# A change to a kernel

A Trainium2 kernel in raw Bass. Each change is traced through the code before it is run; then its result is given, and at the end why.

## The inputs

From the reference program:

~~~python
D_MODEL = 1024
BATCH = 1
SEQ = 1024
DEPTH = 2
GRID_W = 64
CTX_LEN = 256
ROPE_THETA = 10000.0
Q_BLOCK = 128
EPS = 1e-6
HALF_WIDTH = D_MODEL // 2
A_HEAD_DIM = 64
A_HEADS = HALF_WIDTH // A_HEAD_DIM
A_KV_HEADS = 2
A_WIDTH = A_HEADS * A_HEAD_DIM
A_KV_WIDTH = A_KV_HEADS * A_HEAD_DIM
B_HEAD_DIM = 128
B_HEADS = HALF_WIDTH // B_HEAD_DIM
B_WIDTH = B_HEADS * B_HEAD_DIM
B_CONV = 3
B_CHUNK = 128
IN_EVEN = A_WIDTH + 2 * A_KV_WIDTH + 4 * B_WIDTH + 4 * B_HEADS
MIX_EVEN = A_WIDTH + B_WIDTH
C_HEAD_DIM = 64
C_V_DIM = 2 * C_HEAD_DIM
C_HEADS = HALF_WIDTH // C_V_DIM
C_WIDTH = C_HEADS * C_V_DIM
D_HEADS = 4
D_Q_LORA = 256
D_KV_LORA = 128
D_NOPE = 64
D_ROPE = 32
D_V_DIM = HALF_WIDTH // D_HEADS
D_WIDTH = D_HEADS * D_V_DIM
IN_ODD = 3 * C_WIDTH + D_Q_LORA + D_KV_LORA + D_ROPE
MIX_ODD = C_WIDTH + D_WIDTH
N_EXPERTS = 32
N_GROUPS = 4
TOP_K = 2
D_EXPERT = 512
MOE_BLOCK = 128
kernel_name = "hybrid_gqa_mlstm_diffattn_mla_moe_prefix_dit"
~~~

The reference program's inputs, by name, type and shape:

~~~text
x: float32 [1, 1024, 1024]
c: float32 [1, 1024]
ctx: float32 [1, 256, 1024]
c_ctx: float32 [1024]
w_ada: float32 [2, 1024, 6144]
b_ada: float32 [2, 6144]
g_mix: float32 [2, 1024]
g_ffn: float32 [2, 1024]
e_w_in: float32 [1, 1024, 2832]
e_w_out: float32 [1, 1024, 1024]
e_g_q: float32 [1, 64]
e_g_k: float32 [1, 64]
e_conv_w: float32 [1, 3, 1024]
e_conv_b: float32 [1, 1024]
e_b_gates: float32 [1, 16]
e_g_h: float32 [1, 512]
o_w_in: float32 [1, 1024, 1952]
o_w_out: float32 [1, 1024, 1024]
o_g_qc: float32 [1, 64]
o_g_kc: float32 [1, 64]
o_lam: float32 [1, 4, 64]
o_g_sub: float32 [1, 128]
o_g_cq: float32 [1, 256]
o_w_uq: float32 [1, 256, 384]
o_g_ckv: float32 [1, 128]
o_w_ukv: float32 [1, 128, 768]
o_g_qd: float32 [1, 96]
o_g_kd: float32 [1, 96]
w_router: float32 [1024, 32]
b_router: float32 [32]
w1: float32 [2, 32, 1024, 512]
w3: float32 [2, 32, 1024, 512]
w2: float32 [2, 32, 512, 1024]
~~~

## The kernel

This version passes the check below. Parts that the changes do not touch are left out, as marked.

~~~python
import math
from contextlib import ExitStack
import numpy as np
import concourse.bass as bass
from concourse import mybir
F32 = mybir.dt.float32
I32 = mybir.dt.int32
U32 = mybir.dt.uint32
F32R = mybir.dt.float32r
ALU = mybir.AluOpType
ACT = mybir.ActivationFunctionType
AX = mybir.AxisListType
P = 128
D = 1024
KD = D // P
# ... lines 16 to 90 left out
        mm = pe.matmul(ps[:, (at + m) * 2:(at + m) * 2 + 2], row[:, m * P:(m + 1) * P], L.pick[:, :], start=True, stop=True)
# ... lines 92 to 104 left out
def modulation(nc, g, A, L):
    with nc.cleanup_on_exit():
# ... lines 107 to 123 left out
        with nc.Block() as block:
# ... lines 125 to 144 left out
            def _(pe):
                pe.wait_ge(const_in, 16)
                pe.wait_ge(vec_in, 16 * 7)
                pe.transpose(ps_cols[:, 0:COLS_A], rows_a[:, :], g.ident[0:COLS_A, 0:COLS_A])
                pe.transpose(ps_cols[:, 128:128 + COLS_B], rows_b[:, :], g.ident[0:COLS_B, 0:COLS_B]).then_inc(turned, 1)
# ... lines 150 to 163 left out
            def _(act):
                act.wait_ge(c.sem, 3)
                act.activation(th[:, :], g.cols[:, 0:2 * KD], ACT.Tanh, scale=0.5).then_inc(tanh_done, 1)
                for q in range(EARLY):
# ... lines 168 to 170 left out
                    act.copy(mrow[:, q % 2, :], ps_mod[:, q % 2, :]).then_inc(row_out, 1)
# ... lines 172 to 176 left out
            def _(dve):
# ... lines 178 to 181 left out
                dve.tensor_tensor(L.pick[:, :], g.ident[:, 0:2], g.ident[:, 32:34], ALU.add).then_inc(*c.up())
                dve.wait_ge(*c.now())
                dve.tensor_tensor(L.pick[:, :], L.pick[:, :], g.ident[:, 64:66], ALU.add).then_inc(*c.up())
                dve.wait_ge(*c.now())
                dve.tensor_tensor(L.pick[:, :], L.pick[:, :], g.ident[:, 96:98], ALU.add).then_inc(picked, 1)
# ... lines 187 to 245 left out
def even_project(nc, g, A, L):
    QK = AW + AKW
    Z0, V0 = W_Z, W_V
    with nc.cleanup_on_exit():
        w, x = L.w, L.x
        hT = nc.alloc_sbuf_tensor("hT", [P, 2, KD, P], F32)
        S = Shared()
        qk = nc.alloc_sbuf_tensor("qk", [P, QK], F32)
        S.sq = nc.alloc_sbuf_tensor("sq", [P, QK], F32)
        S.nrm = nc.alloc_sbuf_tensor("nrm", [P, QK], F32)
        qkr = S.sq
        S.ra = nc.alloc_sbuf_tensor("ra", [P, AH + AKV, AD // 2], F32)
        S.rb = nc.alloc_sbuf_tensor("rb", [P, AH + AKV, AD // 2], F32)
        vo = nc.alloc_sbuf_tensor("vo", [P, 2 * BW], F32)
        S.ss = nc.alloc_sbuf_tensor("hn_ss", [P, 16], F32)
        S.r = nc.alloc_sbuf_tensor("hn_r", [P, 16], F32)
        S.s1 = nc.alloc_sbuf_tensor("hn_s1", [P, 16], F32)
        S.s2 = nc.alloc_sbuf_tensor("hn_s2", [P, 16], F32)
# ... lines 264 to 278 left out
        with nc.Block() as block:
# ... lines 280 to 296 left out
            def _(pe):
                pe.sem_inc(qt_done, 1)
                def transposes(i, h):
# ... lines 300 to 303 left out
                    for half in range(2):
                        for k in range(4 * half, 4 * half + 4):
                            mm = pe.transpose(ps_ab[:, h, half, (k % 4) * P:(k % 4) * P + P], x[:, h, k * P:(k + 1) * P], g.ident)
                        mm.then_inc(t_done, 1)
                def rows(i, h, groups):
                    pe.wait_ge(h_act, i * 2 + h + 1)
                    pe.wait_ge(h_dve, i * 2 + h + 1)
                    for n in groups:
# ... lines 312 to 318 left out
                        for k in range(KD):
                            mm = pe.matmul(ps_r[:, n, 0:cols[1] - cols[0]], hT[:, h, k, :], w[:, k, cols[0]:cols[1]],
                                           start=k == 0, stop=k == KD - 1)
                        mm.then_inc(r_done, 1)
                def channels(i, h):
                    if place_of(i, h)[0]:
                        pe.wait_ge(L.w_in[2], 16)
                    for half in range(2):
                        for cc in range(4 * half, 4 * half + 4):
                            for k in range(KD):
                                mm = pe.matmul(ps_ab[:, h, half, (cc % 4) * P:(cc % 4) * P + P], w[:, k, Z0 + cc * P:Z0 + (cc + 1) * P],
                                               hT[:, h, k, :], start=k == 0, stop=k == KD - 1)
                        mm.then_inc(z_done, 1)
                def turn_qk(i, h):
# ... lines 333 to 337 left out
                    for j in range(4):
                        pe.transpose(ps_ab[:, h, 0, j * P:(j + 1) * P], qkr[:, j * P:(j + 1) * P], g.ident)
                    pe.transpose(ps_ab[:, h, 1, 0:P], qkr[:, AW:AW + P], g.ident).then_inc(qt_done, 1)
# ... lines 341 to 354 left out
            def _(act):
                act.sem_inc(r_act, 3)
# ... lines 357 to 363 left out
                def modulate(i, h):
                    act.wait_ge(t_done, i * 4 + 2 * h + 1)
                    for k in range(4):
                        gain, shift = modulation_of(g, 0, i, h, k)
                        m = act.activation(hT[:, h, k, :], ps_ab[:, h, 0, k * P:(k + 1) * P], ACT.Identity, scale=gain, bias=shift)
                    m.then_inc(h_act, 1)
                def rows_out(i, h):
                    act.wait_ge(r_done, i * 8 + 4 * h + 1)
                    act.wait_ge(qk_ready, i * 2 + h + 1)
                    act.copy(qk[:, 0:AW].rearrange("p (h k d) -> p k h d", k=AKV, d=AD),
                             ps_r[:, 0, :].rearrange("p (k h d) -> p k h d", k=AKV, d=AD)).then_inc(r_act, 1)
                def v_out(i, h):
                    act.wait_ge(r_done, i * 8 + 4 * h + 3)
                    act.wait_ge(vo_out, i * 32 + 16 * h + 16)
                    act.copy(vo[:, 0:BW], ps_r[:, 2, :]).then_inc(r_act, 1)
# ... lines 379 to 383 left out
                def channels_out(i, h):
                    act.wait_ge(z_done, i * 4 + 2 * h + 1)
                    act.copy(L.zT[:, 0:4, bass.ds(i * 256 + h * P, P)],
                             ps_ab[:, h, 0, :].rearrange("p (a n) -> p a n", n=P)).then_inc(z_act, 1)
                def q_out(i, h):
                    act.wait_ge(qt_done, i * 2 + h + 2)
                    act.copy(L.qT[:, :, bass.ds(i * 256 + h * P, P)],
                             ps_ab[:, h, 0, :].rearrange("p (a n) -> p a n", n=P)).then_inc(qt_act, 1)
                act.sem_inc(vo_out, 16)
                act.sem_inc(qk_ready, 1)
# ... lines 394 to 405 left out
                act.sem_inc(x_sq, 2)
# ... lines 407 to 411 left out
            def _(dve):
                dve.sem_inc(r_dve, 1)
# ... lines 414 to 419 left out
                def modulate(i, h):
                    dve.wait_ge(t_done, i * 4 + 2 * h + 2)
                    for k in range(4, 8):
                        gain, shift = modulation_of(g, 0, i, h, k)
                        m = dve.tensor_scalar(hT[:, h, k, :], ps_ab[:, h, 1, (k - 4) * P:(k - 3) * P], gain, shift, ALU.mult, ALU.add)
# ... lines 425 to 431 left out
                def norm_rope(i, h):
# ... lines 433 to 441 left out
                    dve.sem_inc(qk_ready, 1)
# ... lines 443 to 460 left out
                dve.sem_inc(xh_ready, 2)
# ... lines 462 to 467 left out
def even_mlstm(nc, g, A, L):
# ... lines 469 to 471 left out
    with nc.cleanup_on_exit():
# ... lines 473 to 528 left out
        with nc.Block() as block:
# ... lines 530 to 558 left out
            def _(pool):
# ... lines 560 to 563 left out
                pool.sem_inc(staged, 20)
# ... lines 565 to 585 left out
            def _(pe):
                pe.sem_inc(c_done, 4)
# ... lines 588 to 601 left out
                pe.transpose(ps_k[:, 1, 0:P], a_col, g.ident).then_inc(gp, 1)
                pe.wait_ge(gd, 2)
                pe.transpose(ps_k[0:1, 0, P:2 * P], m_col[:, 0:1], g.ident).then_inc(gp, 1)
                product(1)
                pe.wait_ge(gd, 3)
                pe.matmul(ps_n[:, 1, 0:1], m_row[0:1, 2, :], g.ident[0:1, 0:1], start=True, stop=True).then_inc(gp, 1)
                turn(0)
                pe.wait_ge(gd, 6)
                pe.transpose(ps_k[:, 1, P:2 * P], mx_row, g.ident).then_inc(gp, 1)
                pe.wait_ge(ga, 2)
                pe.transpose(ps_k[:, 0, 2 * P:3 * P], g_row, g.ident)
                pe.transpose(ps_k[:, 0, 3 * P:4 * P], ai_row, g.ident).then_inc(gp, 1)
                pe.wait_ge(gd, 8)
                pe.matmul(ps_s[:, 0, 0:P], g.ident[:, P - 1:P].to_broadcast([P, P]), ai_col, start=True, stop=True)
                pe.matmul(ps_s[:, 1, 0:P], g.ident[:, 0:1].to_broadcast([P, P]), ai_col, start=True, stop=True).then_inc(gp, 1)
# ... lines 617 to 626 left out
                def keys(u, b):
                    pe.wait_ge(kg_ready, u + 2)
                    for h in range(BH):
                        mm = pe.transpose(ps_k[:, 0, h * P:(h + 1) * P], ks[:, b, h, :], g.ident)
# ... lines 631 to 656 left out
            def _(act):
                act.sem_inc(w_ready, 4)
                act.sem_inc(kg_ready, 2)
                def ada_out(n):
# ... lines 661 to 663 left out
                    act.copy(mrow[:, n % 2, :], ps_c[:, n % 2, :]).then_inc(ada_row, 1)
# ... lines 665 to 699 left out
            def _(dve):
# ... lines 701 to 736 left out
                dve.sem_inc(gd, 1)
# ... lines 738 to 746 left out
                dve.sem_inc(gd, 1)
# ... lines 748 to 757 left out
                dve.sem_inc(tabs_ready, 1)
                def convolve(i, par):
# ... lines 760 to 773 left out
                    dve.sem_inc(conv_out, 1)
# ... lines 775 to 787 left out
                dve.sem_inc(z_ready, 1)
                dve.sem_inc(sw_ready, 2)
                dve.sem_inc(n_done, 2)
                dve.sem_inc(h_out, 2)
                dve.sem_inc(c_out, 4)
# ... lines 793 to 836 left out
def even_attend(nc, g, A, L):
# ... lines 838 to 872 left out
    with nc.cleanup_on_exit():
# ... lines 874 to 881 left out
        ps_t = nc.alloc_psum_tensor("ea_ps_t", [P, 2, 512], F32)
# ... lines 883 to 893 left out
        with nc.Block() as block:
            @block.tensor
            def _(pe):
# ... lines 897 to 906 left out
                def turn(n, i):
# ... lines 908 to 913 left out
                    for m in range(4):
                        kt, kv = 2 * i + m // 2, m % 2
                        mm = pe.transpose(ps_t[:, group % 2, m * P:(m + 1) * P], sx[n % 3][:, kv, kt * P:(kt + 1) * P], g.ident)
                    mm.then_inc(t_done, 1)
                def spread(t):
# ... lines 919 to 921 left out
                    for j in range(NJ):
                        for kv in range(AKV):
                            mm = pe.matmul(ps_t[AD * kv:AD * kv + AD, group % 2, j * P:(j + 1) * P],
                                           inv[:, t % 2, kv * NJ + j:kv * NJ + j + 1].to_broadcast([P, AD]), g.ident, start=True, stop=True)
# ... lines 926 to 957 left out
            def _(act):
# ... lines 959 to 967 left out
                def turn_out(n, i):
# ... lines 969 to 975 left out
                    act.copy(pT[:, t % 2, 2 * i:2 * i + 2, :, j * P:(j + 1) * P],
                             ps_t[:, group % 2, :].rearrange("p (k v q) -> p k v q", k=2, v=AKV)).then_inc(t_act, 1)
                def spread_out(t):
# ... lines 979 to 981 left out
                    act.copy(rb[:, t % 2, :], ps_t[:, r_group[t] % 2, :]).then_inc(t_act, 1)
# ... lines 983 to 993 left out
            def _(dve):
# ... lines 995 to 1011 left out
                def turn_out(n, i):
# ... lines 1013 to 1017 left out
                    dve.tensor_copy(pT[:, t % 2, 2 * i:2 * i + 2, :, j * P:(j + 1) * P],
                                    ps_t[:, group % 2, :].rearrange("p (k v q) -> p k v q", k=2, v=AKV)).then_inc(t_dve, 1)
# ... lines 1020 to 1046 left out
def broadcast_rows(pe, g, ps, col, done):
    for k in range(KD):
        mm = pe.matmul(ps[:, k * P:(k + 1) * P], col[:, k:k + 1].to_broadcast([P, P]), g.ident, start=True, stop=True)
    mm.then_inc(done, 1)
def mix_out(nc, g, A, layer, M, R):
# ... lines 1052 to 1063 left out
    with nc.cleanup_on_exit():
# ... lines 1065 to 1093 left out
        with nc.Block() as block:
# ... lines 1095 to 1144 left out
            def _(pe):
# ... lines 1146 to 1154 left out
                def cat(n):
# ... lines 1156 to 1161 left out
                    for half in range(2 - NH, 2):
                        for k in range(4):
                            mm = pe.transpose(ps_c[:, half, k * P:(k + 1) * P], M.halves[half](tile)[:, k * P:(k + 1) * P], g.ident)
# ... lines 1165 to 1178 left out
                def turn_f(n):
# ... lines 1180 to 1182 left out
                    for half in range(2):
                        for k in range(4 * half, 4 * half + 4):
                            mm = pe.transpose(ps_f[:, half, (k % 4) * P:(k % 4) * P + P], f[:, n % 2, k * P:(k + 1) * P], g.ident)
# ... lines 1186 to 1207 left out
            def _(act):
                for n in range(NROW):
                    act.wait_ge(row_mm, n + 1)
                    act.copy(rows[:, n, :], ps_row[n % 2]).then_inc(row_out, 1)
                def cat_out(n):
                    if n > 1:
                        act.wait_ge(o_done, n - 1)
                    for half in range(2 - NH, 2):
                        act.wait_ge(c_done, NH * n + half + NH - 1)
                        act.copy(cT[:, n % 2, 4 * half:4 * half + 4, :], ps_c[:, half, :].rearrange("p (k t) -> p k t", t=P)).then_inc(c_act, 1)
                def f_out(n):
                    if n:
                        act.wait_ge(r_done, n)
                    for half in range(2):
                        act.wait_ge(f_done, 2 * n + half + 1)
                        act.copy(fT[:, 4 * half:4 * half + 4, :], ps_f[:, half, :].rearrange("p (k t) -> p k t", t=P)).then_inc(f_act, 1)
# ... lines 1224 to 1243 left out
            def _(dve):
# ... lines 1245 to 1247 left out
                for a, b in groups:
# ... lines 1249 to 1258 left out
                    dve.sem_inc(stats, 1)
# ... lines 1260 to 1299 left out
def odd_front(nc, g, A, L, R):
# ... lines 1301 to 1308 left out
    with nc.cleanup_on_exit():
# ... lines 1310 to 1313 left out
        hT = L.scratch[:, 4 * D:6 * D].rearrange("p (b k t) -> p b k t", b=2, t=P)
# ... lines 1315 to 1330 left out
        ps_x = nc.alloc_psum_tensor("of_ps_x", [P, 2, 512], F32)
        bank = {"q": 0, "k": 1, "v": 2, "l": 3}
# ... lines 1333 to 1342 left out
        with nc.Block() as block:
# ... lines 1344 to 1389 left out
            def _(pe):
                for n, (kind, ps) in enumerate(((1, ps_a), (0, ps_x))):
                    broadcast_rows(pe, g, ps[:, :, :].rearrange("p a n -> p (a n)"), g.mod[:, V_G2 * KD:V_G2 * KD + KD, kind], row_mm)
                def turn_x(n):
                    pe.wait_ge(xh_ready, n + 1)
                    if n:
                        pe.wait_ge(h_ready, n)
                        pe.wait_ge(zt_out, n)
                    else:
                        pe.wait_ge(row_out, 2)
                    if n > 1:
                        pe.wait_ge(qt_out, n - 1)
                    for k in range(KD):
                        mm = pe.transpose(ps_a[:, k // 4, (k % 4) * P:(k % 4 + 1) * P], y[:, 0, k * P:(k + 1) * P], g.ident)
                    mm.then_inc(t_done, 1)
                def rows(n, m):
# ... lines 1406 to 1415 left out
                    for k in range(KD):
                        mm = pe.matmul(ps_r[:, bank[m], 0:b - a], hT[:, n % 2, k, :], w[:, k, a:b], start=k == 0, stop=k == KD - 1)
                    mm.then_inc(done[m], 1)
                def turn_qk(n):
                    pe.wait_ge(qkr_ready, n + 1)
                    pe.wait_ge(h_ready, min(n + 2, NT))
                    for half in range(0 if lat(n) else 1, 2):
                        for j in range(4):
                            mm = pe.transpose(ps_a[:, half, j * P:(j + 1) * P], qkr[:, half * CW + j * P:half * CW + (j + 1) * P], g.ident)
                    mm.then_inc(qt_done, 1)
                def turn_lat(n):
# ... lines 1427 to 1430 left out
                    for half in range(0 if lat(n) else 1, 2):
                        for j in range(4):
                            mm = pe.transpose(ps_x[:, half, j * P:(j + 1) * P], qkr2[:, half * DH + j, :], g.ident)
                    mm.then_inc(lt_done, 1)
                def turn_z(n):
# ... lines 1436 to 1438 left out
                    for k in range(0 if lat(n) else 2, 3):
                        mm = pe.transpose(ps_a[:, 0, k * P:(k + 1) * P], zl[:, k * P:(k + 1) * P], g.ident)
                    mm.then_inc(zt_done, 1)
                def up(n):
# ... lines 1443 to 1452 left out
                    for half, ps in enumerate((ps_r[:, bank["k"], 0:KV], ps_x[:, 0, 0:KV])):
                        mm = pe.matmul(ps, zT[:, 2, :], wukv[:, half * KV:(half + 1) * KV], start=True, stop=True)
                    mm.then_inc(u_done, 1)
                turn_x(0)
                for n in range(NT):
# ... lines 1458 to 1467 left out
                    if n + 1 < NT:
                        turn_x(n + 1)
# ... lines 1470 to 1473 left out
            def _(act):
                act.wait_ge(row_mm, 1)
                act.copy(ctx_row, ps_a[:, :, :]).then_inc(row_out, 1)
                act.wait_ge(row_mm, 2)
                act.copy(row, ps_x[:, :, :].rearrange("p a n -> p (a n)")).then_inc(row_out, 1)
# ... lines 1479 to 1484 left out
                def modulate(n):
# ... lines 1486 to 1489 left out
                    for k in range(KD):
                        m = act.activation(hT[:, n % 2, k, :], ps_a[:, k // 4, (k % 4) * P:(k % 4 + 1) * P], ACT.Identity,
                                           scale=g.gain[:, 1, 0, k:k + 1, kind], bias=g.mod[:, 48 + V_SH1 * KD + k:48 + V_SH1 * KD + k + 1, kind])
                    m.then_inc(h_ready, 1)
                def latent_out(n):
# ... lines 1495 to 1499 left out
                    act.copy(zl[:, :], ps_r[:, bank["l"], 0:LZ + DR])
                    act.activation(zj[:, 0:DQL], ps_r[:, bank["l"], 0:DQL], ACT.Square, accum_out=zs[:, 0:1])
                    act.activation(zj[:, DQL:LZ], ps_r[:, bank["l"], DQL:LZ], ACT.Square, accum_out=zs[:, 1:2]).then_inc(out["l"], 1)
                def k_out(n):
# ... lines 1504 to 1506 left out
                    act.copy(qk[:, CW:], ps_r[:, bank["k"], :]).then_inc(out["k"], 1)
                def q_out(n):
                    if lat(n):
                        act.wait_ge(done["q"], lats(n + 1))
                        act.copy(qk[:, 0:CW], ps_r[:, bank["q"], :]).then_inc(out["q"], 1)
# ... lines 1512 to 1517 left out
                def v_out(n):
# ... lines 1519 to 1521 left out
                    act.copy(vst[:, 0:CW], ps_r[:, bank["v"], :]).then_inc(out["v"], 1)
                def turned_qk(n):
                    act.wait_ge(qt_done, n + 1)
                    if lat(n):
                        act.copy(L.qcT[:, :, (n - NTC) * P:(n - NTC + 1) * P], ps_a[:, 0, :].rearrange("p (a n) -> p a n", n=P))
                    act.copy(L.kcT[:, :, n * P:(n + 1) * P], ps_a[:, 1, :].rearrange("p (a n) -> p a n", n=P)).then_inc(qt_out, 1)
                def turned_lat(n):
                    act.wait_ge(lt_done, n + 1)
                    if lat(n):
                        act.copy(L.qdT[:, :, (n - NTC) * P:(n - NTC + 1) * P], ps_x[:, 0, :].rearrange("p (a n) -> p a n", n=P))
                    act.copy(L.kdT[:, :, n * P:(n + 1) * P], ps_x[:, 1, :].rearrange("p (a n) -> p a n", n=P)).then_inc(lt_out, 1)
                def turned_z(n):
# ... lines 1534 to 1537 left out
                    act.copy(zT[:, a:, :], ps_a[:, 0, a * P:3 * P].rearrange("p (k t) -> p k t", t=P)).then_inc(zt_out, 1)
                def up_out(n):
# ... lines 1540 to 1544 left out
                    if lat(n):
                        act.copy(qk2[:, 0:DH, :], ps_r[:, bank["l"], 0:QW].rearrange("p (n d) -> p n d", d=DK))
                    for half, ps in enumerate((ps_r[:, bank["k"], 0:KV], ps_x[:, 0, 0:KV])):
                        kv = ps.rearrange("p (n d) -> p n d", d=DN + DV)
                        act.copy(qk2[:, DH + 2 * half:DH + 2 * half + 2, 0:DN], kv[:, :, 0:DN])
                        act.copy(vst[:, CW + half * 2 * DV:CW + (half + 1) * 2 * DV].rearrange("p (n d) -> p n d", d=DV), kv[:, :, DN:])
                    act.copy(qk2[:, DH:, DN:DK], zl[:, LZ:].unsqueeze(1).to_broadcast([P, DH, DR])).then_inc(u_out, 1)
# ... lines 1552 to 1586 left out
            def _(dve):
# ... lines 1588 to 1644 left out
                def heads_out(n):
# ... lines 1646 to 1659 left out
                    dve.sem_inc(qkr_ready, 1)
                def latent_heads_out(n):
# ... lines 1662 to 1675 left out
                    dve.sem_inc(lr_ready, 1)
# ... lines 1677 to 1699 left out
def odd_attend(nc, g, A, L):
# ... lines 1701 to 1716 left out
    with nc.cleanup_on_exit():
# ... lines 1718 to 1723 left out
        ps_t = nc.alloc_psum_tensor("oa_ps_t", [P, 2, 512], F32)
# ... lines 1725 to 1729 left out
        with nc.Block() as block:
# ... lines 1731 to 1736 left out
            def _(pe):
# ... lines 1738 to 1749 left out
                def turn(J, gi):
# ... lines 1751 to 1759 left out
                    for at, kt in enumerate(GROUPS[gi]):
                        mm = pe.transpose(ps_t[:, group % 2, at * P:(at + 1) * P], sx[:, n % 3, m, kt * P:(kt + 1) * P], g.ident)
# ... lines 1762 to 1793 left out
            def _(act):
# ... lines 1795 to 1798 left out
                def turn_out(J, gi):
# ... lines 1800 to 1803 left out
                    act.copy(pT[:, J % 3, kts[0] * P:(kts[-1] + 1) * P], ps_t[:, (NG_ * J + gi) % 2, 0:len(kts) * P]).then_inc(t_out, 1)
# ... lines 1805 to 1879 left out
def route(nc, g, A, layer, R, nt, block):
# ... lines 1881 to 1897 left out
    half, base = sb("half", NE), sb("base", NE)
# ... lines 1899 to 1903 left out
    ps_a = R.ps_u[:, 0, :]
    ps_b = R.ps_u[:, 1, :]
    ps_c = R.ps_y[:, 0, :]
    ps_d = R.ps_y[:, 1, :]
    ps_l = R.ps_l[:, :]
    c = Count(nc, tag + "dve_step")
    R.tabled, R.listed, R.ada_done = s("tabled"), s("listed"), s("ada_done")
# ... lines 1911 to 1914 left out
    ps_mod = (R.ps_g[:, :], R.ps_x[:, :])
# ... lines 1916 to 1931 left out
    def _(act):
        for n in range(len(chunks)):
# ... lines 1934 to 1936 left out
            act.copy(mrow[:, n % 2, :], ps_mod[n % 2]).then_inc(ada_row, 1)
# ... lines 1938 to 1949 left out
    def _(pe):
# ... lines 1951 to 1955 left out
        def turn(n):
            pe.wait_ge(ada_row, n + 1)
            ada_turn(pe, g, R.ps_t[:, :], 4 * n, mrow[:, n % 2, :], ada_turned)
# ... lines 1959 to 1965 left out
        pe.matmul(ps_d[:, 0:NE], spread2[0:NE, :], g.ident[0:NE, 0:NE], start=True, stop=True).then_inc(base_in, 1)
# ... lines 1967 to 1971 left out
        for a in range(2 * nt):
            if a % PIECE == 0:
                pe.wait_ge(low_in, a // PIECE + 1)
            mm = pe.matmul(ps_l[:, 0:LISTW], low[:, a * P:(a + 1) * P], high[:, a * LISTW:(a + 1) * LISTW], start=a == 0, stop=a == 2 * nt - 1)
# ... lines 1976 to 1980 left out
    def _(dve):
# ... lines 1982 to 2022 left out
        dve.tensor_tensor(diag[0:NE, :], code[0:NE, :], g.ident[0:NE, 0:NE], ALU.mult).then_inc(*c.up())
# ... lines 2024 to 2052 left out
        dve.sem_inc(ranked, 1)
# ... lines 2054 to 2093 left out
        dve.sem_inc(R.tabled, 1)
        for t in range(1, nt):
            own()
            dve.tensor_tensor(sel[:, t * NE:(t + 1) * NE], sel[:, (t - 1) * NE:t * NE], ps_b[:, (t - 1) * NE:t * NE], ALU.add).then_inc(*c.up())
        own()
        dve.tensor_tensor(key[:, 0:n], key[:, 0:n], sel[:, 0:n], ALU.add).then_inc(*c.up())
        dve.wait_ge(base_in, 1)
        own()
        dve.scalar_tensor_tensor(out=te(key), in0=ps_d[:, 0:NE].unsqueeze(1).to_broadcast([P, nt, NE]), scalar=2048.0, in1=te(key),
                                 op0=ALU.mult, op1=ALU.add).then_inc(*c.up())
        pl = place[:, :].rearrange("p (t k) -> p t k", k=2)
        for k, one in enumerate((one1, one2)):
            own()
            dve.tensor_tensor(te(one), te(one), te(key), ALU.mult).then_inc(*c.up())
            own()
            dve.tensor_reduce(pl[:, :, k], te(one), AX.X, ALU.add).then_inc(*c.up())
        own()
        dve.tensor_copy(place_i[:, :], place[:, :]).then_inc(*c.up())
        own()
        dve.tensor_scalar(lo[:, :], place_i[:, :], 2047, None, ALU.bitwise_and).then_inc(*c.up())
        dve.tensor_scalar(hi[:, :], place_i[:, :], 11, None, ALU.logical_shift_right).then_inc(*c.up())
        own()
        dve.tensor_copy(rank_f[:, :], lo[:, :]).then_inc(*c.up())
        dve.tensor_scalar(lo[:, :], lo[:, :], 6, None, ALU.logical_shift_right).then_inc(*c.up())
        dve.tensor_copy(hi_f[:, :], hi[:, :]).then_inc(*c.up())
        own()
        dve.tensor_copy(sixty_f[:, :], lo[:, :]).then_inc(*c.up())
        dve.tensor_tensor(rank_f[:, :], rank_f[:, :], hi_f[:, :], ALU.add).then_inc(*c.up())
        own()
        dve.scalar_tensor_tensor(out=R.dest[:, 0:2 * nt], in0=sixty_f[:, :], scalar=float(HALF), in1=rank_f[:, :], op0=ALU.mult, op1=ALU.add).then_inc(*c.up())
        own()
        dve.tensor_scalar(lo[:, :], R.dest[:, 0:2 * nt], P - 1, None, ALU.bitwise_and).then_inc(*c.up())
        dve.tensor_scalar(hi[:, :], R.dest[:, 0:2 * nt], 7, None, ALU.logical_shift_right).then_inc(*c.up())
        own()
        dve.tensor_copy(lo_f[:, :], lo[:, :]).then_inc(*c.up())
        dve.tensor_copy(hi_f[:, :], hi[:, :]).then_inc(*c.up())
        own()
        h3 = high[:, :].rearrange("p (a b) -> p a b", b=LISTW)
        dve.tensor_tensor(h3, row_no[:, 0:LISTW].unsqueeze(1).to_broadcast([P, 2 * nt, LISTW]), hi_f[:, :].unsqueeze(2).to_broadcast([P, 2 * nt, LISTW]), ALU.is_equal).then_inc(*c.up())
        own()
        h4 = high[:, :].rearrange("p (t b) -> p t b", b=2 * LISTW)
        dve.tensor_tensor(h4, h4, tok[:, :].unsqueeze(2).to_broadcast([P, nt, 2 * LISTW]), ALU.mult).then_inc(*c.up())
        own()
        for a in range(0, 2 * nt, PIECE):
            w = min(PIECE, 2 * nt - a)
            dve.tensor_tensor(low[:, a * P:(a + w) * P].rearrange("p (a b) -> p a b", b=P), row_no[:, :].unsqueeze(1).to_broadcast([P, w, P]),
                              lo_f[:, a:a + w].unsqueeze(2).to_broadcast([P, w, P]), ALU.is_equal).then_inc(low_in, 1)
        dve.tensor_tensor(gs[:, 2 * nt:3 * nt], gs[:, 0:nt], gs[:, nt:2 * nt], ALU.add).then_inc(*c.up())
        own()
        dve.reciprocal(gs[:, 3 * nt:4 * nt], gs[:, 2 * nt:3 * nt]).then_inc(*c.up())
        own()
        for k in range(2):
            dve.tensor_tensor(R.gate[:, 0:nt, k], gs[:, k * nt:(k + 1) * nt], gs[:, 3 * nt:4 * nt], ALU.mult).then_inc(*c.up())
        dve.wait_ge(list_mm, 1)
        dve.tensor_copy(R.list[:, :], ps_l[:, 0:LISTW]).then_inc(R.listed, 1)
        at = slice(4 * chunks[0], 4 * chunks[-1] + 4)
        dve.wait_ge(ada_turned, len(chunks))
        dve.tensor_tensor(g.mod[:, at, :], R.ps_t[:, 0:8 * len(chunks)].rearrange("p (a w) -> p a w", w=2),
                          g.ba[:, at].unsqueeze(2).to_broadcast([P, 4 * len(chunks), 2]), ALU.add).then_inc(R.ada_done, 1)
        if layer == 0:
            dve.wait_ge(R.ada_done, 1)
            ada_gain(dve, g, 1, 1).then_inc(*c.up())
            own()
def experts_of(sp, R, pair):
    return [sp.value_load(R.perm[0:1, bass.ds(pair * 2 + h, 1)], min_val=0, max_val=NE - 1) for h in range(2)]
def load_chunk(sp, A, layer, R, e, u, c):
    slot = (u * PER_PAIR + c) % RING
    for h in range(2):
        if c < 8:
            name, k2 = ("w1", "w3")[c // 4], c % 4
            src = A[name][layer, bass.ds(e[h], 1), k2 * 256:(k2 + 1) * 256, :].rearrange("o (k p) n -> p (o k) n", p=P)
            dst = R.w[:, slot, h, :].rearrange("p (k n) -> p k n", n=DE)
        else:
            src = A["w2"][layer, bass.ds(e[h], 1), (c - 8) * P:(c - 7) * P, :].rearrange("o p n -> p (o n)")
            dst = R.w[:, slot, h, :]
        sp.dma_start(dst, src).then_inc(R.w_in[slot], 16)
def experts(nc, g, A, layer, M, R, block):
    tag = f"ex{layer}_"
    def s(name):
        return nc.alloc_semaphore(tag + name)
    idx = nc.alloc_sbuf_tensor(tag + "idx", [P, 1], I32)
# ... lines 2175 to 2181 stand in the diff
        s("gate_done"), s("up_done"), s("th_done"), s("th_used"), s("h_ready"), s("h_turned"), s("hT_ready"))
    y_done, y_act, y_dve, y_st = s("y_done"), s("y_act"), s("y_dve"), s("y_st")
    def total_rounds(eng):
        return eng.value_load(R.table[0:1, NPAIR:NPAIR + 1], min_val=NPAIR, max_val=MAXB)
    @block.sync
    def _(sp):
        def last_round(pair):
            entry = sp.value_load(R.table[0:1, pair:pair + 1], min_val=0, max_val=32 * 64 - 1)
            last = entry // 32 + entry % 32 + pair
            return nc.s_assert_within(last, 0, MAXB - 1, skip_runtime_bounds_check_because="MAXB rounds at most")
        for pair in range(1, NPAIR):
            e = experts_of(sp, R, pair)
            for c in range(PER_PAIR):
                q = pair * PER_PAIR + c
                if q < RING:
                    continue
                of, chunk = (q - RING) // PER_PAIR, (q - RING) % PER_PAIR
                if c == 0 or chunk == 0:
                    last = last_round(of)
                sp.wait_ge(w_used, last * PER_PAIR + (chunk + 2))
                load_chunk(sp, A, layer, R, e, pair, c)
        if layer:
            sp.wait_ge(w_used, last * PER_PAIR + (R.x_chunks[-1] + 2))
            for n in range(NTL):
                sp.dma_start(R.x_left[:, n, :], M.x_rows(n)).then_inc(R.x_in, 16)
    @block.gpsimd
    def _(pool):
        def gather(gb):
            pool.tensor_copy(idx[:, 0:1], R.list[:, bass.ds(gb, 1)]).then_inc(idx_done, 1)
            pool.wait_ge(idx_done, gb + 1)
            pool.sem_inc(idx_seen, 1)
            pool.indirect_dma_start(out=xg[:, :], out_offset=None, in_=R.f_dram,
                                    in_offset=bass.IndirectOffsetOnAxis(idx[:, 0:1].bitcast(U32), 0)).then_inc(gathered, 16)
        pool.wait_ge(R.listed, 1)
        gather(0)
        total = total_rounds(pool)
        with pool.Fori(0, total) as gb:
            pool.wait_ge(x_turned, gb * 2 + 2)
            gather(nc.s_assert_within(gb + 1, 1, MAXB, skip_runtime_bounds_check_because="a round more than there are, which nothing reads"))
        pool.wait_ge(gathered, total * 16 + 16)
# ... lines 2222 to 2239 stand in the diff
                mm = pe.transpose(ps_t[:, k * P:(k + 1) * P], hr[:, k * P:(k + 1) * P], g.ident)
            mm.then_inc(h_turned, 1)
        def round_of(pair, gb):
            def take(c):
                q = pair * PER_PAIR + c
                pe.wait_ge(R.w_in[q % RING], (q // RING + 1) * 32)
            def weight(c):
                return R.w[:, (pair * PER_PAIR + c) % RING, :, :]
            def used(mm):
                mm.then_inc(w_used, 1)
            pe.wait_ge(x_act, gb + 1)
            for k in range(KD):
# ... lines 2252 to 2258 stand in the diff
                                   start=k == 0, stop=k == KD - 1)
                    if k % 2 == 0 and h == 0:
                        used(mm)
            mm.then_inc(gate_done, 1)
            for f in range(2):
                for k in range(KD):
                    if k % 2 == 0 and f == 0:
                        take(4 + k // 2)
                    for h in range(2):
                        rows = slice(h * HALF, (h + 1) * HALF)
                        at = (k % 2) * DE + f * 256
                        mm = pe.matmul(ps_u[rows, f, 0:256], xT[:, k, rows], weight(4 + k // 2)[:, h, at:at + 256],
# ... lines 2271 to 2280 stand in the diff
                take(8 + k)
                if k == 0:
                    pe.wait_ge(hT_ready, gb * 2 + 1)
                if k == 2:
                    pe.wait_ge(hT_ready, gb * 2 + 2)
                for half in range(2):
                    for h in range(2):
                        rows = slice(h * HALF, (h + 1) * HALF)
                        mm = pe.matmul(ps_y[rows, half, :], hT[:, k, rows], weight(8 + k)[:, h, half * 512:(half + 1) * 512],
                                       start=k == 0, stop=k == 3)
                        if half == 0 and h == 0:
# ... lines 2292 to 2303 stand in the diff
            entry = pe.value_load(R.table[0:1, pair:pair + 1], min_val=0, max_val=32 * 64 - 1)
            start = nc.s_assert_within(entry // 32, 0, MAXB - NPAIR, skip_runtime_bounds_check_because="MAXB rounds at most, one each for the pairs") + pair
            rounds = nc.s_assert_within(entry % 32 + 1, 1, 32, skip_runtime_bounds_check_because="each pair has a round")
            with pe.Fori(0, rounds) as b:
                round_of(pair, nc.s_assert_within(start + b, 0, MAXB - 1, skip_runtime_bounds_check_because="MAXB rounds at most"))
    @block.scalar
    def _(act):
        act.sem_inc(th_used, 1)
# ... lines 2312 to 2318 stand in the diff
        with act.Fori(0, total) as gb:
            act.wait_ge(gate_done, gb + 1)
            act.wait_ge(th_used, gb + 1)
            act.activation(th[:, :], ps_g[:, :], ACT.Tanh, scale=0.5).then_inc(th_done, 1)
            copy_x(gb + 1)
            act.wait_ge(y_done, gb * 2 + 1)
            act.wait_ge(y_st, gb * 16 + 16)
            act.copy(y[:, 0:512], ps_y[:, 0, :]).then_inc(y_act, 1)
            act.wait_ge(y_act, gb + 2)
            act.wait_ge(y_dve, gb + 2)
            act.dma_start(R.y_dram[bass.ds(gb * P, P), :], y[:, :]).then_inc(y_st, 16)
        act.wait_ge(y_st, total * 16 + 16)
        act.sem_inc(written, 1)
    @block.vector
# ... lines 2333 to 2339 stand in the diff
            dve.wait_ge(th_done, gb + 1)
            dve.scalar_tensor_tensor(out=hr[:, :], in0=th[:, :], scalar=1.0, in1=ps_g[:, :], op0=ALU.add, op1=ALU.mult).then_inc(th_used, 1)
            dve.wait_ge(th_used, gb + 2)
            for f in range(2):
# ... lines 2344 to 2349 stand in the diff
            dve.wait_ge(y_done, gb * 2 + 2)
            dve.wait_ge(y_st, gb * 16 + 16)
            dve.tensor_copy(y[:, 512:1024], ps_y[:, 1, :]).then_inc(y_dve, 1)
def combine(nc, g, A, M, R):
    def s(name):
        return nc.alloc_semaphore("cb_" + name)
    x = R.x_left
    y = R.w[:, 0:NTL, :, :]
    row = R.w[:, NTL, 0, :]
    ps = R.ps_u[:, :, :].rearrange("p a n -> p (a n)")
    row_mm, row_out, y_scaled, x_new, x_st = s("row_mm"), s("row_out"), s("y_scaled"), s("x_new"), s("x_st")
    y_in = [s(f"y_in{n}") for n in range(NTL)]
    c = Count(nc, "cb_dve_step")
    with nc.Block() as block:
        @block.sync
        def _(sp):
            for n in range(NTL):
                sp.wait_ge(x_new, n + 1)
                sp.dma_start(R.final(n), x[:, n, :]).then_inc(x_st, 16)
            sp.wait_ge(x_st, 16 * NTL)
        @block.gpsimd
        def _(pool):
            for n in range(NTL):
                for k in range(2):
                    pool.indirect_dma_start(out=y[:, n, k, :], out_offset=None, in_=R.y_dram,
                                            in_offset=bass.IndirectOffsetOnAxis(R.dest[:, 2 * n + k:2 * n + k + 1].bitcast(U32), 0)).then_inc(y_in[n], 16)
            for n in range(NTL):
                pool.wait_ge(y_in[n], 32)
        @block.tensor
        def _(pe):
            broadcast_rows(pe, g, ps, g.mod[:, 48 + V_G2 * KD:48 + V_G2 * KD + KD, 0], row_mm)
        @block.scalar
        def _(act):
            act.wait_ge(row_mm, 1)
            act.copy(row, ps).then_inc(row_out, 1)
            for n in range(NTL):
                act.wait_ge(y_in[n], 32)
                act.activation(y[:, n, 0, :], y[:, n, 0, :], ACT.Copy, scale=R.gate[:, n, 0:1]).then_inc(y_scaled, 1)
        @block.vector
        def _(dve):
            def own():
                dve.wait_ge(*c.now())
            dve.wait_ge(row_out, 1)
            dve.wait_ge(R.x_in, 16 * NTL)
            for n in range(NTL):
                y0, y1 = y[:, n, 0, :], y[:, n, 1, :]
                dve.wait_ge(y_scaled, n + 1)
                dve.scalar_tensor_tensor(out=y0, in0=y1, scalar=R.gate[:, n, 1:2], in1=y0, op0=ALU.mult, op1=ALU.add).then_inc(*c.up())
                own()
                dve.tensor_tensor(y0, y0, row, ALU.mult).then_inc(*c.up())
                own()
                dve.tensor_tensor(x[:, n, :], x[:, n, :], y0, ALU.add).then_inc(x_new, 1)
def ffn(nc, g, A, layer, M, R, nt, upto):
    with nc.cleanup_on_exit():
        with nc.cleanup_on_exit():
            R.list = nc.alloc_sbuf_tensor(f"list{layer}", [P, LISTW], I32)
            R.table = nc.alloc_sbuf_tensor(f"table{layer}", [P, NPAIR + 1], I32)
            R.perm = nc.alloc_sbuf_tensor(f"perm{layer}", [P, NE], I32)
            R.w = nc.alloc_sbuf_tensor(f"w_ring{layer}", [P, RING, 2, 1024], F32)
            R.work = nc.alloc_sbuf_tensor(f"work{layer}", [P, WORK], F32)
            R.w_in = [nc.alloc_semaphore(f"w_in{q}_{layer}") for q in range(RING)]
            done = NPAIR * PER_PAIR - RING
            R.x_chunks = [q - (NPAIR - 2) * PER_PAIR for q in range(done, done + NTL // 2)]
            at = done % RING
            R.x_left = R.w[:, at:at + NTL // 2, :, :].rearrange("p a h d -> p (a h) d")
            R.x_in = nc.alloc_semaphore(f"x_left_in{layer}")
            R.ps_u = nc.alloc_psum_tensor(f"ps_u{layer}", [P, 2, 512], F32)
            R.ps_y = nc.alloc_psum_tensor(f"ps_y{layer}", [P, 2, 512], F32)
            R.ps_l = nc.alloc_psum_tensor(f"ps_l{layer}", [P, 512], F32)
            R.ps_g, R.ps_x, R.ps_t = (nc.alloc_psum_tensor(f"{n}{layer}", [P, 512], F32) for n in ("ps_g", "ps_x", "ps_t"))
            with nc.Block() as block:
                route(nc, g, A, layer, R, nt, block)
                experts(nc, g, A, layer, M, R, block)
            if upto in (5, 6):
                return
            if layer:
                combine(nc, g, A, M, R)
def build(nc, A, out, upto=99, only=None):
    g = Shared()
    g.x_dram = nc.dram_tensor("x_stream", (T, D), F32, kind="Internal").ap()
    g.consts = nc.alloc_sbuf_tensor("consts_sb", [P, NCONST], F32)
    g.ident = g.consts[:, 0:P]
# ... lines 2432 to 2443 left out
    R = Shared()
    R.f_dram = nc.dram_tensor("f_dram", (T, D), F32, kind="Internal").ap()
    g.y_dram = R.y_dram = nc.dram_tensor("y_dram", (P * MAXB, D), F32, kind="Internal").ap()
    R.dest = nc.alloc_sbuf_tensor("dest", [P, 2 * NT], I32)
    R.gate = nc.alloc_sbuf_tensor("gate", [P, NT, 2], F32)
    g.v_dram = nc.dram_tensor("v_dram", (T, CW + DH * DV), F32, kind="Internal").ap()
    R.scores = nc.alloc_sbuf_tensor("scores", [P, NT, NE], F32)
# ... lines 2451 to 2470 left out
        if only is None or 2 in only:
# ... lines 2472 to 2511 left out
    R.final = lambda t: out[0, t * P:(t + 1) * P, :]
# ... lines 2513 to 2557 left out
~~~

## The check

Each version is built for the chip and then run in the instruction-level simulator with its race detector on. The run must end, and the outputs must be finite and agree with the reference within bounds. A version can fail by a data race, a semaphore race, a deadlock, NaN or inf, wrong values, a read of memory that it has not written, or a refusal by the build. The simulator fills memory that was never written with NaN and refuses most reads of bytes that still belong to an earlier tile. The race detector takes semaphore waits and drains, with what follows from them, as order. Queue order serves between TensorE's matmuls and transposes, except in the row-tile case below; on another engine it does not order a compute instruction's write after an earlier compute instruction's read, whatever the distance. It also counts as data races, when nothing orders them, two engines on one PSUM bank and 32-partition quadrant, reads included; two matmuls from different row tiles of one tiling mode into one bank and quadrant; and two Pool instructions in which different Q7 cores both read or both write the same 16 partitions, the cores being counted from each operand's start partition. A wait on an engine's compute instruction covers its earlier compute instructions. Most reads of SBUF or PSUM bytes last written under another tensor's name are refused, padding included.

## Change 1, to the kernel above

~~~diff
--- before.py
+++ after.py
@@ -2175,7 +2175,8 @@
     xg, th, hr, y = R.work[:, 0:D], R.work[:, 2 * D:2 * D + DE], R.work[:, 2 * D + DE:3 * D], R.work[:, 3 * D + DE:4 * D + DE]
     xT = R.work[:, D:2 * D].rearrange("p (k t) -> p k t", t=P)
     hT = R.work[:, 3 * D:3 * D + DE].rearrange("p (k t) -> p k t", t=P)
-    ps_g, ps_u, ps_x, ps_t, ps_y = R.ps_g, R.ps_u, R.ps_x, R.ps_t, R.ps_y
+    ps_g, ps_u, ps_t, ps_y = R.ps_g, R.ps_u, R.ps_t, R.ps_y
+    ps_x = (R.ps_x[:, :], R.ps_l[:, :])
     w_used, written = s("w_used"), s("written")
     idx_done, idx_seen, gathered, x_turned, x_act, x_dve = s("idx_done"), s("idx_seen"), s("gathered"), s("x_turned"), s("x_act"), s("x_dve")
     gate_done, up_done, th_done, th_used, h_ready, h_turned, hT_ready = (
@@ -2222,18 +2223,14 @@
         pool.sem_inc(idx_seen, 1)
     @block.tensor
     def _(pe):
-        pe.sem_inc(x_dve, 1)
         pe.sem_inc(y_act, 1)
         pe.sem_inc(y_dve, 1)
-        def turn_x(gb, half):
-            if half == 0:
-                pe.wait_ge(gathered, gb * 16 + 16)
-                pe.wait_ge(x_dve, gb + 1)
-            else:
-                pe.wait_ge(x_act, gb + 1)
-            for k in range(4):
-                mm = pe.transpose(ps_x[:, k * P:(k + 1) * P], xg[:, (4 * half + k) * P:(4 * half + k + 1) * P], g.ident)
-            mm.then_inc(x_turned, 1)
+        def turn_x(gb):
+            pe.wait_ge(gathered, gb * 16 + 16)
+            for half in range(2):
+                for k in range(4):
+                    mm = pe.transpose(ps_x[half][:, k * P:(k + 1) * P], xg[:, (4 * half + k) * P:(4 * half + k + 1) * P], g.ident)
+                mm.then_inc(x_turned, 1)
         def turn_h(gb, f):
             pe.wait_ge(h_ready, gb * 2 + f + 1)
             for k in range(2 * f, 2 * f + 2):
@@ -2252,7 +2249,7 @@
                 if k % 2 == 0:
                     take(k // 2)
                 if k == 4:
-                    pe.wait_ge(x_dve, gb + 2)
+                    pe.wait_ge(x_dve, gb + 1)
                 for h in range(2):
                     rows = slice(h * HALF, (h + 1) * HALF)
                     mm = pe.matmul(ps_g[rows, :], xT[:, k, rows], weight(k // 2)[:, h, (k % 2) * DE:(k % 2 + 1) * DE],
@@ -2271,10 +2268,10 @@
                                        start=k == 0, stop=k == KD - 1)
                         if h == 0 and (f == 0 and k == 0 or f == 1 and k % 2 == 0 and k):
                             used(mm)
-                    if f == 1 and k == 3:
-                        turn_h(gb, 0)
                 mm.then_inc(up_done, 1)
-            turn_x(gb + 1, 0)
+            turn_h(gb, 0)
+            turn_x(gb + 1)
+            turn_h(gb, 1)
             pe.wait_ge(y_act, gb + 1)
             pe.wait_ge(y_dve, gb + 1)
             for k in range(4):
@@ -2292,12 +2289,8 @@
                             used(mm)
                     if k == 3:
                         mm.then_inc(y_done, 1)
-                if k == 0:
-                    turn_h(gb, 1)
-                if k == 1:
-                    turn_x(gb + 1, 1)
-        turn_x(0, 0)
-        turn_x(0, 1)
+        pe.wait_ge(R.listed, 1)
+        turn_x(0)
         pe.wait_ge(R.ada_done, 1)
         pe.wait_ge(R.tabled, 1)
         for pair in range(NPAIR):
@@ -2312,7 +2305,7 @@
         act.sem_inc(y_st, 16)
         def copy_x(gb):
             act.wait_ge(x_turned, gb * 2 + 1)
-            act.copy(xT[:, 0:4, :], ps_x[:, :].rearrange("p (k t) -> p k t", t=P)).then_inc(x_act, 1)
+            act.copy(xT[:, 0:4, :], ps_x[0].rearrange("p (k t) -> p k t", t=P)).then_inc(x_act, 1)
         copy_x(0)
         act.wait_ge(R.tabled, 1)
         total = total_rounds(act)
@@ -2333,7 +2326,7 @@
     def _(dve):
         def copy_x(gb):
             dve.wait_ge(x_turned, gb * 2 + 2)
-            dve.tensor_copy(xT[:, 4:8, :], ps_x[:, :].rearrange("p (k t) -> p k t", t=P)).then_inc(x_dve, 1)
+            dve.tensor_copy(xT[:, 4:8, :], ps_x[1].rearrange("p (k t) -> p k t", t=P)).then_inc(x_dve, 1)
         copy_x(0)
         total = total_rounds(dve)
         with dve.Fori(0, total) as gb:
@@ -2344,6 +2337,7 @@
                 cols = slice(f * 256, (f + 1) * 256)
                 dve.wait_ge(up_done, gb * 2 + f + 1)
                 dve.scalar_tensor_tensor(out=hr[:, cols], in0=hr[:, cols], scalar=0.5, in1=ps_u[:, f, 0:256], op0=ALU.mult, op1=ALU.mult).then_inc(h_ready, 1)
+            for f in range(2):
                 dve.wait_ge(h_turned, gb * 2 + f + 1)
                 dve.tensor_copy(hT[:, 2 * f:2 * f + 2, :], ps_t[:, f * 256:(f + 1) * 256].rearrange("p (k t) -> p k t", t=P)).then_inc(hT_ready, 1)
             copy_x(gb + 1)
~~~

### Trace

1. Hunks in order.
 - Names: `ps_x` becomes the pair `(R.ps_x, R.ps_l)`, so half 1 of the turned x moves to the list bank.
 - `turn_x`: loses its half argument and its waits on `x_dve` and `x_act`; the initial `pe.sem_inc(x_dve, 1)` goes.
 - Gate loop: the wait becomes `x_dve, gb + 1`.
 - Up loop: `turn_h(gb, 0)` moves out of f=1, k=3 to after both halves. Then come `turn_x(gb + 1)` and `turn_h(gb, 1)`, all before the down product.
 - Down loop: `turn_h(gb, 1)` and `turn_x(gb+1, 1)` leave it. The prologue becomes `pe.wait_ge(R.listed, 1)` and `turn_x(0)`.
 - Scalar `copy_x` reads `ps_x[0]`; vector `copy_x` reads `ps_x[1]`.
 - Vector: the f loop is split, so both `hr` products come first and both `hT` copies after.

2. New use of `ps_l`. In `route` the TensorE matmul writes `ps_l[:, 0:LISTW]`, and the vector engine reads it with `dve.tensor_copy(R.list[:, :], ps_l[:, 0:LISTW]).then_inc(R.listed, 1)`. Can the first turn hit that read? `pe.wait_ge(R.listed, 1)` stands before `turn_x(0)` and closes it. The transposes fill all 512 columns (four of 128), so the copy `ps_x[1].rearrange(...)` reads only written words. Each of `ps_x` and `ps_l` is [P, 512] F32, that is 2048 bytes, one bank each, and both were already allocated.

3. `R.ps_x` after the route. It serves as `ps_mod[1]`; the scalar engine reads it and increments `ada_row`, and TensorE's `turn(n)` waits `ada_row, n + 1`. The calls of `turn` are among left-out lines. The first write to it already came at this place, and this wait structure is not altered.

4. `x_dve` counts. Without the seed, vector `copy_x(0)` makes it 1. Round 0 waits `gb + 1` = 1 at k=4; round 5 waits 6, which `copy_x(5)` in round 4 gives. The last round waits `total`, also given. The old value gb+2 matched the seed, so the counts agree.

5. Removed waits of `turn_x`. Does `turn_x(gb+1)` overwrite a bank still being read? Bank `R.ps_x` is read by scalar `copy_x(gb)`, which increments `x_act` to gb+1. TensorE waited `x_act, gb + 1` at the round's start. Bank `ps_l` is read by vector `copy_x(gb)`, and `x_dve, gb + 1` was waited at k=4 of the gate loop. Both precede `turn_x(gb+1)`, so each bank is free.

6. The reuse of `xT`. Scalar `copy_x(1)` waits `x_turned` = 3, incremented by transposes issued after all gate and up matmuls of round 0. The Trainium skill's page on TensorE says matmuls start and complete in program order, so those reads of `xT` are over. Vector `copy_x(1)` waits 4, likewise later.

7. The gather. Pool waits `x_turned, gb * 2 + 2` and then gathers gb+1 into `xg`. At gb=0 the value 2 comes from `turn_x(0)`, so `gathered` reaches 32 and TensorE's wait of 16+16 in round 0 is met. In the last round the gather numbered `total` supplies `total*16+16`. No cycle appears here.

8. The `hr` chain. For gb=0 the vector engine waits `up_done` 1, writes `hr[:, 0:256]`, and `h_ready` becomes 1; it then waits `up_done` 2, writes `hr[:, 256:512]`, and `h_ready` becomes 2. TensorE's `turn_h(0, 0)` waits 1 and `turn_h(0, 1)` waits 2. Nothing in the vector engine's first loop waits on the turns, so there is no deadlock.

9. Bank `ps_t`. `turn_h(0, 0)` writes columns 0 to 255 and increments `h_turned` to 1. `turn_h(0, 1)` writes columns 256 to 511 of the same 2 KiB bank, all four quadrants. The vector engine, after `dve.wait_ge(h_turned, gb * 2 + f + 1)` with value 1, reads `ps_t[:, 0:256]`. What keeps the second turn off the bank during that read?

10. The old order: the vector engine did product 0, wait, copy 0 (`hT_ready` 1), product 1 (`h_ready` 2). TensorE's wait for `h_ready` 2 thus covered copy 0, since a wait on an engine's compute instruction covers its earlier compute instructions. The call also stood after down k=0, which had waited `hT_ready, gb * 2 + 1`.

11. The new order: product 1 raises `h_ready` to 2 before copy 0 is issued. So `turn_h(0, 1)` waits on something that precedes copy 0. The `hT_ready` waits now stand after it, in the down loop.

12. Does `turn_x(gb+1)` between them order anything? Its only wait is `gathered`, from Pool, whose gather(1) depends on `x_turned` 2, given in the prologue. No vector instruction after product 1 is in that chain. Eight transposes may take time, but time is not order.

13. In the other direction, copy 0 waits only `h_turned` 1, not 2, so it is not ordered after `turn_h(0, 1)` either. The vector read of `ps_t` and the TensorE write to `ps_t` are unordered on one bank and in the same quadrants. The columns are disjoint, but the Trainium skill's page on PSUM states that disjoint columns of one bank and quadrant still collide. The same holds in every round.

14. Remaining places. Copy 1 waits `h_turned` 2. The next round's `turn_h` follows the down loop's wait `hT_ready, gb * 2 + 2`, so the bank is free by then. `hT` is rewritten only after `h_turned` of the next round, issued after the down matmuls that read it. `hr` is rewritten after the vector engine has passed `h_turned` gb*2+2. The `ps_t` use in `route` is closed by `pe.wait_ge(R.ada_done, 1)`.

15. Weighing: the ps_x/ps_l split is sound, and counts, liveness and operands hold. The split f loop, together with moving `turn_h(gb, 1)` ahead of the `hT_ready` waits, leaves `ps_t` with a TensorE write and a vector read that no semaphore orders, from round 0. The forecast is that the race detector reports a PSUM bank conflict there before any value check.

Verdict before the run: it fails with a data race (chance of passing: 4 in 100).

### Result

The version failed with a data race.

~~~text
PsumBankConflict: PSUM bank conflict (core 0): PE WRITE(ps_t0) and the earlier DVE READ(ps_t0) both use PSUM bank 7, partitions 0-31, and nothing orders them: the earlier instruction is DVE instruction #1592 and engine PE is only synchronized with DVE instructions through #1591.
Prior Instruction I-13191 : DVE TensorCopy wait:S[ex0_h_turned]>=R[DVE_tmp_13182] out=[dt.float32@work0_set+3072:[[4704, 128], [1, 256]]] in=[dt.float32@ps_t0_set:[[512, 128], [1, 256]]]  update:S[ex0_hT_ready]++1
Current Instruction I-11036 :  PE Matmult wait:S[ex0_h_ready]>=R[PE_tmp_11033] out=[dt.float32@ps_t0_set+256:[[512, 128], [1, 128]]] in=[dt.float32@consts_sb_set:[[768, 128], [1, 128]], dt.float32@work0_set+2816:[[4704, 128], [1, 128]]] start_tensor_calc=True stop_tensor_calc=True is_transpose=True tile_size=(128, 128) tile_position=(0, 0) 
~~~

## Trying a fix

Steps 9 to 13 found this. PSUM bank 7 is `ps_t0`; DVE #1592 (I-13191), whose update is `ex0_hT_ready`, is copy 0, and PE's I-11036 at offset 256 is the first transpose of `turn_h(gb, 1)`, covered only through product 1, #1591.

~~~diff
--- before.py
+++ after.py
@@ -2272,4 +2272,5 @@
             turn_h(gb, 0)
             turn_x(gb + 1)
+            pe.wait_ge(hT_ready, gb * 2 + 1)
             turn_h(gb, 1)
             pe.wait_ge(y_act, gb + 1)
~~~

The new wait counts copy 0 of the round, so TensorE enters the bank only after that read. Copy 0 needs only `h_turned` gb*2+1, which `turn_h(gb, 0)` has already supplied, so no cycle arises. Copy 1 still follows `h_turned` gb*2+2, now issued after the wait, so its increment is ordered too. The later `hT_ready` waits stay valid. The remaining risk is a fault elsewhere in the change that the first one hid. Chance of passing: 92 in 100.

The patched version passed the check.

The pass confirms that the wait on copy 0 cures the fault; the patched version was not run on a chip. It adds no more order than the bank needs: half 1's transposes may no longer overlap copy 0, while the split vector loop, the early turns and the `ps_x` pair stay. The down loop's `hT_ready` wait at k=0 is now redundant. No further place to mend shows in the printed lines.

## Why change 1 failed

The rule is the one on the Trainium skill's PSUM page: a TensorE write and a VectorE read on one bank and quadrant collide, disjoint columns included. Before the change, product 1 followed copy 0 on the vector engine, and the second turn also stood behind the down loop's first `hT_ready` wait. A chip that overlapped the two accesses would raise `PSUM_COLLISION` and could return wrong data (not run).

The trace in hindsight. The forecast was right. Steps 9 to 13 decided it, and the message confirms their pair.

Recounted: `x_dve` 1 at round 0 and 6 at round 5; `gathered` 32 at the first `turn_x(1)`; `x_turned` 3 and 4 for the next copies; 512 F32 columns in 2048 bytes.

Step 3 rests partly on left-out calls of `turn`. The pass of the patched version, which keeps the `ps_x`/`ps_l` split, settles for the checker the doubts of steps 2 to 7.

To carry over. When a consumer loop is split or a TensorE write moves ahead of a wait, recheck whether the waits before that write still cover the other engines' earlier accesses to the whole PSUM bank in the quadrants written, not only to the columns written.
